# A change to a kernel

A Trainium2 kernel in raw Bass. Each change is traced through the code before it is run; then its result is given, and at the end why.

## The inputs

From the reference program:

~~~python
D_MODEL = 1024
BATCH = 1
SEQ = 256
DEPTH = 2
POOL_GROUPS = 4
POOL_GROUP_DIM = 128
POOL_WIDTH = POOL_GROUPS * POOL_GROUP_DIM
POOL_WINDOWS = (2, 4, 8, 16)
LRU_HEADS = 10
LRU_HEAD_DIM = 128
LRU_WIDTH = LRU_HEADS * LRU_HEAD_DIM
CONV_WIDTH = 4
LRU_C = 8.0
D_FF = 2816
EPS = 1e-6
IN_WIDTH = POOL_WIDTH + 2 * LRU_WIDTH + 2 * D_MODEL
GRID_W = 64
CTX_LEN = 256
N_MIXERS = 2
RMS_EPS = 1e-6
RW_HEAD = 64
RW_WIDTH = D_MODEL
RW_HEADS = RW_WIDTH // RW_HEAD
W_LORA = 64
A_LORA = 64
RW_IN_COLS = 4 * RW_WIDTH + 2 * (W_LORA + A_LORA)
RW_MIX_COLS = 3 * RW_WIDTH + 2 * (W_LORA + A_LORA)
GN_EPS = 64e-5
DA_HEADS = 8
DA_HEAD = 64
DA_VHEAD = 2 * DA_HEAD
DA_QW = DA_HEADS * 2 * DA_HEAD
DA_VW = DA_HEADS * DA_VHEAD
DA_GW = DA_VW
DA_IN_COLS = 2 * DA_QW + DA_VW + DA_GW
SUBLN_EPS = 1e-5
ROPE_THETA = 10000.0
ROPE_FREQS = DA_HEAD // 4
Q_BLOCK = 128
N_A = (DEPTH + 1) // 2
N_B = DEPTH // 2
_drawn_inputs = setup_inputs
def setup_inputs(seed=0):
    out = dict(first_inputs(seed))
    for name, value in second_inputs(seed + 1).items():
        if name != "x":
            out[name + "_2"] = value
    return out
def setup_inputs(seed=0):
    import zlib
    import numpy as np
    out = dict(_drawn_inputs(seed))
    spreads = {}
    factors = {'norm_ffn1': 4.375,
     'norm_mix': 3.768,
     'pool_b': 6.376,
     'conv_b': 3.109,
     'lru_b_a': 8.0,
     'lru_b_x': 8.0,
     'norm_ffn2': 5.512,
     'final_norm': 2.673,
     'norm_g_2': 6.323,
     'rw_w2_2': 64.0,
     'rw_a0_2': 6.805,
     'rw_a2_2': 7.511,
     'rw_ka_2': 2.861,
     'rw_gn_g_2': 64.0,
     'rw_gn_b_2': 64.0,
     'da_qn_2': 64.0,
     'da_kn_2': 64.0,
     'da_lam_2': 5.321,
     'da_subln_2': 64.0,
     'rw_kk_2': 8.0}
    for name, (base, spread) in spreads.items():
        noise = np.random.default_rng([zlib.crc32(name.encode()), seed]).standard_normal(out[name].shape)
        drawn = base * np.exp(spread * noise) if base else spread * noise
        out[name] = jnp.asarray(drawn.astype(out[name].dtype))
    for name, factor in factors.items():
        out[name] = (out[name] * factor).astype(out[name].dtype)
    return out
~~~

## The kernel

This version passes the check below. Parts that the changes do not touch are left out, as marked.

~~~python
import math
import numpy as np
import concourse.bass as bass
from concourse import mybir
F32 = mybir.dt.float32
ALU = mybir.AluOpType
ACT = mybir.ActivationFunctionType
AX_X = mybir.AxisListType.X
P = 128
D = 1024
DC = D // P
T = 256
EPS = 1e-6
LAYERS = 2
# ... lines 15 to 22 left out
SLOT_TILES = 16
RING = 5
BANKS = 8
def slots_of(tiles):
    return -(-tiles // (SLOT_TILES * RING)) * RING
MIXER_TILES = (PG + 2 * LH + 2 * DC) * DC + 2 * LH + PG + PG * DC + LH * DC + DC * DC
MIXER_PAD = -MIXER_TILES % SLOT_TILES
FIRST_TILES = 2 * 3 * FC * DC + MIXER_TILES + MIXER_PAD
FIRST_SLOTS = -(-LAYERS * FIRST_TILES // SLOT_TILES)
# ... lines 32 to 40 left out
PAIRS = D // (2 * HEAD)
# ... lines 42 to 53 left out
DA_HEADS = 8
GRID_W = 64
ROPE_FREQS = HEAD // 4
# ... lines 57 to 67 left out
LOADS_BEFORE_A = FIRST_SLOTS
SECOND_A_FROM = FIRST_SLOTS % RING
# ... lines 70 to 72 left out
RING_AT_REST = RING + LOADS_BEFORE_B
def part_left(ring_slot):
    return RING + LOADS_BEFORE_A + ring_slot - SECOND_A_FROM + 1
FIRST_PAIR_PARTS_LEFT = part_left(SECOND_A_FROM + SECOND_A_SLOTS - 3)
LAST_PART_LEFT = part_left(SECOND_A_FROM + SECOND_A_SLOTS - 5)
def landed_before(ring_part):
    return len(range(ring_part, LOADS_BEFORE_B, RING)) - (ring_part < RING_SHIFT)
def constants():
# ... lines 81 to 101 left out
    place = np.where((f // (2 * ROPE_FREQS) == 0)[:, None], (t // GRID_W)[None], (t % GRID_W)[None])
    angle = (place.astype(np.float32) * freq.astype(np.float32)[:, None]).astype(np.float32)
# ... lines 104 to 109 left out
    table.update(rope_turn=np.kron(np.eye(2), turn), rope_cos=np.tile(np.cos(angle), (2, 1)),
                 rope_sin=np.tile(np.sin(angle), (2, 1)))
# ... lines 112 to 123 left out
def down_plan():
    plan = []
    for i in range(DOWN_SLOTS):
        units = {}
        for place in range(QUADS):
            unit, pair = divmod(i * QUADS + place, DOWN_PAIRS)
            units.setdefault(unit, []).append((place, pair))
# ... lines 131 to 134 left out
class Order:
    def __init__(self, after=None, follow=None, **lanes):
# ... lines 137 to 140 left out
        self.place, self.taken_by = {}, {}
# ... lines 142 to 145 left out
    def add(self, name, by, lane="main"):
        self.lane_place[name] = lane, len(self.in_lane[lane])
        self.in_lane[lane].append(name)
        self.count[by] += 1
        self.taken_by[name] = by, self.count[by]
        self.place[name] = len(self.names)
        self.names.append(name)
    def take_earlier(self, name, passed):
        by, n = self.taken_by[name]
        self.taken_by[name] = by, n - len(passed)
        for one in passed:
            by, n = self.taken_by[one]
            self.taken_by[one] = by, n + 1
    def bank(self, name):
        lane, place = self.lane_place[name]
        return self.banks[lane][place % len(self.banks[lane])]
    def full(self, name):
        return self.full0 + self.place[name] + 1
    def taken(self, name):
        by, n = self.taken_by[name]
        return self.taken0[by] + n
    def one_round_before(self, name):
        lane, place = self.lane_place[name]
        names, banks = self.in_lane[lane], len(self.banks[lane])
        if place < banks:
# ... lines 171 to 174 left out
        else:
            name = names[place - banks]
# ... lines 177 to 241 left out
RKV_UNITS = 3 * DC // 2
# ... lines 243 to 245 left out
def second_a_order():
    o = Order(FIRST, follow={"late": "main", "side": "main"}, main=(0, 1, 2, 5, 6, 7), late=(), side=())
# ... lines 248 to 250 left out
    for u in range(RKV_UNITS):
# ... lines 252 to 258 left out
    for lane, banks in (("late", (0, 1, 2, 5)), ("side", (6, 7))):
        o.banks[lane] = sorted(banks, key=lambda bank: len(left) - 1 - left[::-1].index(bank))
    for m in range(3 * DC, 4 * DC):
        if m < 3 * DC + 2:
            kind = "wa"[m - 3 * DC]
            o.add((kind, 0, 0), "act", "side")
            o.add((kind, 0, 1), "act", "side")
        o.add(("rw_in", m), "act", "late")
        if m == 3 * DC + 1:
            o.add(("kk_norm", 0), "dve", "side")
# ... lines 269 to 273 left out
def scan_tiles(q, place):
    pair, g = divmod(q, GROUPS)
    inside, ahead, behind = 0 <= pair < PAIRS, pair + 1 < PAIRS, pair >= 1
# ... lines 277 to 285 stand in the diff
            names += [("bonus", pair, "dve")]
        if g == 3 and behind:
            names += [("o_norm", pair - 1, "dve")]
    if place == "end":
        if g == 0 and ahead:
            names += [("a", pair + 1, 0, "act"), ("a", pair + 1, 1, "act")]
        if g == 1 and behind:
            names += [("o_mean", pair - 1, "dve")]
        if g == 2 and behind:
            names += [("o_var", pair - 1, "act")]
        if g == 3 and pair + 2 < PAIRS:
            names += [("w", pair + 2, 0, "act"), ("w", pair + 2, 1, "act")]
# ... lines 298 to 303 stand in the diff
                o.add(tuple(name), by)
    return o
SCAN = scan_order()
ITEMS = tuple(("k", h) for h in range(DA_HEADS)) + tuple(("q", h) for h in range(DA_HEADS))
HALVES = 2 * DA_HEADS
def second_b_order():
# ... lines 310 to 314 left out
    for i, item in enumerate(ITEMS):
        o.add(item, "act")
        if i >= 1:
            o.add(("mean_square", i - 1), "act")
        if i >= 2:
# ... lines 320 to 325 stand in the diff
    o.add(("lam",), "act")
    o.add(("v_turned", 0), "act")
    for i in range(HALVES):
        o.add(("scores", i, 0), "act")
        o.add(("scores", i, 1), "act")
        if i >= 1:
            o.add(("probs_turned", i - 1), "act")
# ... lines 333 to 347 stand in the diff
    for i in range(1, HALVES):
        behind = [("probs_turned", i - 1)] + ([("v_turned", i // 2)] if i % 2 == 0 else [])
# ... lines 350 to 352 left out
SECOND_B = second_b_order()
class Semaphores:
    def __init__(self, nc):
        new = nc.alloc_semaphore
        self.first_half_landed = new("first_half_landed")
        self.slot_landed = [new(f"slot_landed_{r}") for r in range(RING)]
        self.bank_full = new("bank_full")
        self.slot_used = new("slot_used")
# ... lines 361 to 365 left out
        self.act_taken = new("act_taken")
        self.dve_chain = new("dve_chain")
# ... lines 368 to 410 left out
        self.lora_zeroed = new("lora_zeroed")
        self.lora_in = new("lora_in")
# ... lines 413 to 421 left out
        self.first_backward_ready = new("first_backward_ready")
# ... lines 423 to 438 left out
        self.g_ready = new("g_ready")
# ... lines 440 to 485 left out
class PeStream:
    def __init__(self, nc, pe, ring, psum, s):
        self.nc, self.pe, self.ring, self.psum, self.s = nc, pe, ring, psum, s
# ... lines 489 to 494 left out
    def wait_for_slot(self, slot):
        self.pe.wait_ge(self.s.slot_landed[slot % RING], (self.landed(slot % RING) + slot // RING + 1) * 16)
# ... lines 497 to 504 left out
    def product(self, name, moving, n=T, ready=None, out=None, last=True, amid=None):
        out = self.bank(name, n) if out is None else out
        for kc, rhs in enumerate(moving):
# ... lines 508 to 514 left out
            mm = self.nc.tensor.matmul(out, self.ring[:, slot % RING, i * P:(i + 1) * P], rhs,
# ... lines 516 to 518 left out
            elif self.to_release:
                mm.then_inc(self.s.slot_used, self.to_release)
# ... lines 521 to 525 left out
    def piece(self, out, rhs, start, stop):
# ... lines 527 to 529 left out
        mm = self.nc.tensor.matmul(out, self.ring[:, slot % RING, i * P:(i + 1) * P], rhs, start=start, stop=stop)
# ... lines 531 to 537 left out
    def finish(self, slots):
# ... lines 539 to 542 left out
        if left:
            self.pe.drain().then_inc(self.s.slot_used, left)
        self.to_release = 0
def build(nc, weights, ada_in, x_in, p1_in, lam_in, const_in, ctx_in, p2_in, c_in, lora_in, lam_vec_in, out):
    s = Semaphores(nc)
    psum = nc.alloc_psum_tensor("psum", [P, BANKS, 512], F32)
    ring = nc.alloc_sbuf_tensor("ring", [P, RING, SLOT_TILES * P], F32)
# ... lines 550 to 604 left out
    lora_of = second.take(2, 2, T2)
# ... lines 606 to 669 left out
    q_all, g_all = (rkv[:, (4 + i) * 4:(5 + i) * 4, :].rearrange("p a b -> p (a b)").rearrange("p (h t) -> p h t", t=T)
# ... lines 671 to 673 left out
    attn = Arena(arena, x_at).take(DA_HEADS, T)
    on_scan = Arena(arena, scan_at)
    squares, norms = on_scan.take(2, T2), on_scan.take(2, T2)
    v_feat = lora_of[:, 0, :, :]
    turned_sin = on_scan.take(T)
    maxima, sums = on_scan.take(2, 2), on_scan.take(2, 2)
    o_sums = on_scan.take(DA_HEADS, 2)
# ... lines 681 to 698 left out
    def direction(n, d, eng, tt, ts, link, t_):
# ... lines 700 to 702 left out
        eng.wait_ge(s.slot_used, RING_AT_REST if n else FIRST_PAIR_PARTS_LEFT)
# ... lines 704 to 715 left out
        done = s.first_backward_ready if eng_is_vector(n, d) else s.pair_ready
# ... lines 717 to 724 left out
    with nc.Block() as block:
        @block.sync
        def _(sp):
            for dst, src in ((x, x_in), (p1, p1_in)):
                sp.dma_start(dst, src).then_inc(s.loaded, 16)
            for i in range(LOADS_BEFORE_B):
                r = i % RING
                sp.wait_ge(s.slot_used, i + 1)
# ... lines 733 to 738 left out
            def load_b(i):
                r = (RING_SHIFT + i) % RING
                if i == 0:
                    sp.wait_ge(s.slot_used, RING_AT_REST)
# ... lines 743 to 753 left out
                else:
                    sp.wait_ge(s.slot_used, RING + LOADS_BEFORE_B + i - RING + 1)
# ... lines 756 to 781 left out
            for m in range(DC):
                sp.wait_ge(s.dve_taken, SECOND_B.taken(("da_out", m)))
# ... lines 784 to 786 left out
        def _(pe):
            st = PeStream(nc, pe, ring, psum, s)
            pe.sem_inc(s.slot_used, RING)
# ... lines 790 to 803 left out
            for lay in range(LAYERS):
                xgs = [xg[:, kc, :] for kc in range(DC)]
                def up(ffn, f, i):
# ... lines 807 to 809 left out
                    w = ring[:, slot % RING, :].rearrange("p (w q c) -> p w q c", w=4, q=QUADS)
# ... lines 811 to 813 left out
                    def block(bank, n, left, kind, right):
                        last = bank.shape[1] // P - 1
                        for pair in range(DC // 2):
                            mm = nc.tensor.matmul(bank[:, n * P:(n + 1) * P], left[:, kind, pair, :], right[:, pair, :],
                                                  start=(n == 0 and pair == 0), stop=(n == last and pair == DC // 2 - 1))
                            if st.to_release:
                                mm.then_inc(s.slot_used, st.to_release)
# ... lines 821 to 849 left out
                def down(ffn, f):
                    out_ = {}
                    for i, units in enumerate(DOWN_PLAN):
# ... lines 853 to 858 left out
                        w = ring[:, slot % RING, :].rearrange("p (w q c) -> p w q c", w=4, q=QUADS)
# ... lines 860 to 863 left out
                        for unit, pairs in units:
                            for bank, products in (("first", first), ("second", second)):
# ... lines 866 to 868 left out
                                for n, (left, kind, right) in enumerate(products):
                                    for place, pair in pairs:
                                        if unit == 0 and n == 0 and bank == "first":
                                            pe.wait_ge(s.forms_ready, f * DOWN_PAIRS + pair + 1)
                                        mm = nc.tensor.matmul(out_[name][:, n * P:(n + 1) * P], left[:, kind, place, :],
                                                              right[:, pair, :], start=(n == 0 and pair == 0),
                                                              stop=(n == len(products) - 1 and pair == DOWN_PAIRS - 1))
                                        if st.to_release:
                                            mm.then_inc(s.slot_used, st.to_release)
# ... lines 878 to 921 left out
            st.finish(FIRST_SLOTS)
            st.halved_slot = None
            st.start(SECOND_A)
            st.weights_from(lambda part: LOADS_BEFORE_A // RING, SECOND_A_FROM)
# ... lines 926 to 937 left out
            for c in range(2):
                st.k = at
                for i in range(2):
                    for kc in range(DC):
# ... lines 942 to 946 left out
                        mm = nc.tensor.matmul(lora_banks[i][:, c * T:(c + 1) * T], ring[:, slot % RING, tile_ * P:(tile_ + 1) * P],
# ... lines 948 to 959 left out
            def rkv_unit(u):
# ... lines 961 to 963 left out
                w = ring[:, slot % RING, :].rearrange("p (w q c) -> p w q c", w=4, q=QUADS)
                sum_ = sums_a[u % 2]
                t1, t2, t4, t3 = h_forms
                def block(out_, n, left, kind, right, closes):
                    for pair in range(DC // 2):
                        mm = nc.tensor.matmul(out_[:, n * T:(n + 1) * T], left[:, kind, pair, :], right[:, pair, :],
                                              start=(n == 0 and pair == 0), stop=(closes and pair == DC // 2 - 1))
                        if st.to_release:
                            mm.then_inc(s.slot_used, st.to_release)
# ... lines 973 to 993 left out
            for u in range(RKV_UNITS):
# ... lines 995 to 1012 left out
            def first_gram(q):
                pair, g = divmod(q, GROUPS)
                b = pair % 2
                if g == 0:
                    pe.wait_ge(s.pair_ready, pairs_ready(pair, 1))
                    if pair == 0 and q == 0:
                        pe.wait_ge(s.first_backward_ready, 1)
# ... lines 1020 to 1040 left out
            def lower_product(q, level):
                b = q % 2
                if level == 1:
                    pe.wait_ge(s.inverse_begun[b], q // 2 + 1)
                else:
                    pe.wait_ge(s.xy_taken[b], level_count(q, level - 1))
                for u in range(4):
                    for h in range(2):
                        mm = mm_(ps_t[b][halves[h], u, :], lt_all[halves[h], b, u, :], xy[halves[h], b, 0, u, :],
                                 start=True, stop=True)
                mm.then_inc(s.t_full[b], 1)
# ... lines 1052 to 1067 left out
            def low_rank(out_, kind, n, d):
                i, rows = 0 if kind == "w" else 1, halves[d]
                return mm_(out_, lora_w[rows, i, n, :], lora_of[rows, i, d, :], start=True, stop=True)
            def side(q, place):
                for name in scan_tiles(q, place):
                    kind, n = name[0], name[1]
                    name = name[:-1]
                    out_ = st.bank(name, T2)
                    if kind == "kv":
                        pe.wait_ge(s.gram_taken, q + 1)
                        pe.wait_ge(s.v_landed[q % 2], 4 * 16 * (q // 2 + 1))
                        for u in range(4):
                            jj, d = divmod(u, 2)
                            for h in range(2):
                                mm = mm_(out_[halves[h], u * HEAD:(u + 1) * HEAD], gram_at(q % 2, jj, d, h)[HEAD:P, 0:CHUNK],
                                         uv[HEAD:P, q % 2, u, h * HEAD:(h + 1) * HEAD], start=True, stop=True)
                    elif kind == "kk_norm":
                        mm = spread(out_, kk_root[:, n, :, :])
                    elif kind in ("w", "a"):
                        mm = low_rank(out_, *name)
                    elif kind == "o_mean":
                        pe.wait_ge(s.o_summed, n + 1)
                        mm = mm_(out_, mean_of_head, rkv[:, DC + n, :], start=True, stop=True)
                    elif kind == "o_var":
                        pe.wait_ge(s.o_squared, n + 1)
                        token_sums(out_, kk_sq)
                        continue
                    elif kind == "o_norm":
                        pe.wait_ge(s.o_inverse, n + 1)
                        mm = spread(out_, o_root)
                    elif kind == "bonus":
                        pe.wait_ge(s.bonus_in, n + 1)
                        mm = mm_(out_, same_head, tmp2, start=True, stop=True)
                    mm.then_inc(s.bank_full, 1)
# ... lines 1102 to 1143 left out
            pe.wait_ge(s.lora_in, 4)
# ... lines 1145 to 1153 left out
            first_gram(0)
            rw_in(4 * DC - 2)
# ... lines 1156 to 1172 stand in the diff
                    first_gram(q + 1)
                if k >= 0:
                    state_product(k)
                lower_product(q, 3)
# ... lines 1177 to 1182 left out
                side(q, "middle")
                lower_product(q, 4)
                if ahead:
                    lower_product(q + 1, 1)
# ... lines 1187 to 1189 left out
                if ahead:
                    next_inverse(q + 1, 1)
                lower_product(q, 5)
                if k >= 0:
                    solve(k + 1)
                side(q, "kv")
                if ahead:
                    lower_product(q + 1, 2)
# ... lines 1198 to 1200 left out
                side(q, "end")
                if ahead:
                    next_inverse(q + 1, 2)
            sb = PeStream(nc, pe, ring, psum, s)
            sb.start(SECOND_B)
            sb.weights_from(landed_before, RING_SHIFT)
            def rw_out(pieces):
                for kc, m in pieces:
                    pe.wait_ge(s.y_ready, kc + 1)
                    mm = sb.piece(psum[:, SECOND_B.bank(("rw_out", m)), :], gate[:, kc, :], kc == 0, False)
                    if sb.to_release:
                        mm.then_inc(s.slot_used, sb.to_release)
                        sb.to_release = 0
            def some(n, pieces):
                part, pieces[:n] = pieces[:n], []
                rw_out(part)
# ... lines 1217 to 1222 stand in the diff
                solve(k)
                some(4, pieces)
                out_and_state(k)
                some(4, pieces)
            some(4, pieces)
            pe.wait_ge(s.s_updated, 2 * TURNS + 1)
            pieces = [(kc, m) for kc in range(DC - 1) for m in (4, 5)]
            side(TURNS + 1, "end")
            some(4, pieces)
            side(TURNS + 2, "end")
            some(4, pieces)
            side(TURNS + 3, "middle")
            some(6, pieces)
            pe.wait_ge(s.dve_taken, SCAN.taken(("o_norm", PAIRS - 1)))
            pe.wait_ge(s.act_taken, SCAN.taken(("o_var", PAIRS - 1)))
            some(14, [(kc, m) for kc in range(DC - 1) for m in (6, 7)])
            pe.wait_ge(s.y_ready, DC)
            mean_squares = [psum[:, SECOND_B.bank(("da_mean_square", c)), 0:T] for c in range(2)]
# ... lines 1241 to 1248 left out
            for m in range(DC):
                mm = sb.piece(psum[:, SECOND_B.bank(("rw_out", m)), :], gate[:, DC - 1, :], False, True)
# ... lines 1251 to 1268 left out
            for c in range(2):
                sb.k = at
                for h in range(2):
                    for kc in range(DC):
# ... lines 1273 to 1277 left out
                        mm = mm_(first_banks[h][:, c * T:(c + 1) * T], ring[:, slot % RING, i * P:(i + 1) * P],
# ... lines 1279 to 1291 left out
            def half_of_v(h, half):
                out_ = v_bank[h % 2] if half else sb.bank(("v", h), T2)
                v_bank[h % 2] = out_
                for kc in range(half * 4, half * 4 + 4):
# ... lines 1296 to 1298 left out
                    elif sb.to_release:
                        mm.then_inc(s.slot_used, sb.to_release)
                        sb.to_release = 0
            def turned_v_of(h):
                pe.wait_ge(s.act_taken, SECOND_B.taken(("v", h)))
# ... lines 1304 to 1307 left out
            def gate_of(h):
                sb.product(("g", h), [h2[:, kc, T:] for kc in range(DC)])
# ... lines 1310 to 1314 left out
            def turned_probs(i):
                pe.wait_ge(s.probs_ready, i + 1)
                out_ = sb.bank(("probs_turned", i), T2)
# ... lines 1318 to 1320 left out
            def attend(h):
                pe.wait_ge(s.act_taken, SECOND_B.taken(("probs_turned", 2 * h + 1)))
# ... lines 1323 to 1326 left out
            def sums_of_o(h):
                pe.wait_ge(s.o_squared2, h + 1)
                out_ = sb.bank(("o_sums", h), 2)
# ... lines 1330 to 1332 left out
            def scale_of_o(h):
                pe.wait_ge(s.o_scales, 1)
                out_ = sb.bank(("o_scale", h))
                for c in range(2):
                    mm = mm_(out_[:, c * P:(c + 1) * P], o_sums[:, h, c:c + 1].to_broadcast([P, P]), identity,
                             start=True, stop=True)
                mm.then_inc(s.bank_full, 1)
# ... lines 1340 to 1345 stand in the diff
            pe.wait_ge(s.lam_in, 1)
            mm_(sb.bank(("lam",), 2), mean_of_d[0:HEAD, :], lam_cols[0:HEAD, 0:2], start=True, stop=True)\
                .then_inc(s.bank_full, 1)
            turned_v_of(0)
            for i in range(HALVES):
                if i == 0:
                    pe.wait_ge(s.turned_in, DA_HEADS + 1)
                elif i % 2 == 0:
                    pe.wait_ge(s.turned_in, DA_HEADS + i // 2 + 1)
                scores(i)
                if i >= 1:
                    turned_probs(i - 1)
# ... lines 1358 to 1383 stand in the diff
                for m in range(4):
# ... lines 1385 to 1392 stand in the diff
            sb.finish(RING_SHIFT + SECOND_B_SLOTS)
        @block.scalar
        def _(act):
            act.wait_ge(s.loaded, 2 * 16)
            act.wait_ge(s.tables_ready, 1)
            for lay in range(LAYERS):
# ... lines 1399 to 1412 left out
                def feed_forward(ffn, no):
# ... lines 1414 to 1419 left out
                    def gate_of(j):
                        if j < PLAIN:
                            act.wait_ge(s.dve_taken, FIRST.taken((lay, ffn, "a", j)))
                        else:
                            act.wait_ge(s.gate_in, f * UP_UNITS + j - PLAIN + 1)
                        nc.scalar.activation(sa[:, j % 2, :], ta[:, j % 2, :], ACT.Silu).then_inc(s.gate_silu, 1)
                    for j in range(PLAIN - 1):
                        gate_of(j)
                    if f == 0:
# ... lines 1429 to 1431 left out
                        nc.scalar.activation(c_vecs, c_vecs, ACT.Silu).then_inc(s.c_silu, 1)
                    for i in range(UP_UNITS):
                        gate_of(i + PLAIN - 1)
# ... lines 1435 to 1443 left out
                    gate_of(FC - 1)
# ... lines 1445 to 1503 left out
            for u in range(RKV_UNITS):
# ... lines 1505 to 1520 left out
                if u == RKV_UNITS - 2:
                    act.wait_ge(s.act_taken, SECOND_A.taken(("kk_sums", PAIRS - 1)))
                    nc.scalar.activation(kk_root, kk_root, ACT.Sqrt, bias=eps[:, 1:2]).then_inc(s.kk_rooted, 1)
                if u == RKV_UNITS - 1:
                    act.wait_ge(s.mixed, 2)
                    act.wait_ge(s.lora_zeroed, 1)
                    for i in range(2):
                        for d, rows in enumerate((slice(0, HEAD), slice(HEAD, P))):
                            nc.scalar.activation(lora_of[rows, i, d, :], lora_lo[rows, i, :],
                                                 ACT.Copy if i else ACT.Tanh).then_inc(s.lora_in, 1)
            def take_gate(m):
                act.wait_ge(s.bank_full, SECOND_A.full(("rw_in", m)))
                nc.scalar.activation(gate[:, m - 3 * DC, :], psum[:, SECOND_A.bank(("rw_in", m)), :],
                                     ACT.Silu).then_inc(s.act_taken, 1)
            def scan_tile(*name):
                order = SECOND_A if name in SECOND_A.place else SCAN
# ... lines 1537 to 1546 left out
            def take_gates(kind, n):
                if kind == "w" and n >= 1:
                    act.wait_ge(s.bonus_in, n)
                i, dst, scale, bias = (0, w_of(n), DECAY / 2, eps[:, 4:5]) if kind == "w" else (1, a_of(n), 0.5, eps[:, 5:6])
                order = SCAN if n else SECOND_A
                for d in range(2):
                    src = scan_tile(kind, n, d).rearrange("p (s t) -> p s t", s=2)
                    if d == 1:
                        src = src[:, :, ::-1]
                    at = (2 * i + d) * DC + n
                    nc.scalar.activation(dst[:, d, :].rearrange("p (s t) -> p s t", s=2), src, ACT.Tanh,
                                         scale=0.5, bias=half_b[:, at:at + 1]).then_inc(s.act_taken, 1)
                act.wait_ge(s.act_taken, order.taken((kind, n, 1)))
                nc.scalar.activation(dst, dst, ACT.Identity, scale=scale, bias=bias).then_inc(s.wa_ready, 1)
            def side_head(q):
# ... lines 1562 to 1568 left out
                if g == 3 and pair >= 1:
                    src = scan_tile("o_var", pair - 1)[:, 0:8].rearrange("p (c h) -> p c h", h=2)
                    if pair >= 2:
                        act.wait_ge(s.dve_taken, SCAN.taken(("o_norm", pair - 2)))
                    nc.scalar.activation(o_root, src, ACT.Sqrt, bias=eps[:, 2:3],
# ... lines 1574 to 1581 stand in the diff
                names = scan_tiles(q, "end")
                for kind in ("w", "a"):
                    if names and names[0][0] == kind:
                        take_gates(kind, names[0][1])
# ... lines 1586 to 1614 left out
            take_gates("w", 0)
            take_gates("a", 0)
            act.wait_ge(s.slot_used, LAST_PART_LEFT)
# ... lines 1618 to 1620 left out
            take_gate(3 * DC + 1)
            for m in range(3 * DC + 2, 4 * DC - 1):
                take_gate(m)
# ... lines 1624 to 1629 stand in the diff
                if k >= 0:
                    take_u(k)
                take_inverse(q, 3)
# ... lines 1633 to 1636 left out
                if ahead:
# ... lines 1638 to 1644 left out
                if ahead:
# ... lines 1646 to 1654 left out
            def tile_b(*name, n=T2):
                act.wait_ge(s.bank_full, SECOND_B.full(name))
                return psum[:, SECOND_B.bank(name), 0:n]
            for m in range(DC):
                act.wait_ge(s.ctx_added, m + 1)
                nc.scalar.activation(sq2[:, m, 0:T], xx[:, m, 0:T], ACT.Square).then_inc(s.out_squared, 1)
                act.wait_ge(s.dve_taken, SECOND_B.taken(("rw_out", m)))
                nc.scalar.activation(sq2[:, m, T:], xx[:, m, T:], ACT.Square).then_inc(s.out_squared, 1)
            def root_of(c):
                nc.scalar.activation(norm_buf[:, c * T:(c + 1) * T], tile_b("da_mean_square", c, n=T), ACT.Sqrt,
# ... lines 1665 to 1672 left out
            def root_of_item(i):
                n = T2 if ITEMS[i][0] == "k" else T
                src = tile_b("mean_square", i, n=n)
# ... lines 1676 to 1678 left out
            for i, (kind, h) in enumerate(ITEMS):
                x_all, n = (k_all, T2) if kind == "k" else (q_all, T)
                src = tile_b(kind, h, n=n)
# ... lines 1682 to 1686 left out
            def take_v(h):
                nc.scalar.activation(v_feat[:, h % 2, :], tile_b("v", h), ACT.Copy).then_inc(s.act_taken, 1)
            def take_v_turned(h):
                nc.scalar.activation(v_tok[:, h, :, :], tile_b("v_turned", h).rearrange("p (c e) -> p c e", c=4),
                                     ACT.Copy).then_inc(s.act_taken, 1)
            def take_probs_turned(i):
                h, qb = divmod(i, 2)
                nc.scalar.activation(probs_t[:, h % 2, :, qb * P:(qb + 1) * P],
                                     tile_b("probs_turned", i).rearrange("p (c q) -> p c q", c=4),
                                     ACT.Copy).then_inc(s.act_taken, 1)
            def take_g(h):
                nc.scalar.activation(g_all[:, h, :], tile_b("g", h, n=T), ACT.Copy).then_inc(s.act_taken, 1)
            def square_o(h):
                act.wait_ge(s.dve_taken, SECOND_B.taken(("o", h)))
# ... lines 1701 to 1706 stand in the diff
            for i in range(HALVES):
                if i >= 4 and i % 2 == 0:
# ... lines 1709 to 1714 left out
                for c in range(2):
                    nc.scalar.activation(probs[:, i % 2, c, :], tile_b("scores", i, c), ACT.Exp,
                                         bias=maxima[:, i % 2, c:c + 1], scale=SCALE,
                                         accum_out=sums[:, i % 2, c:c + 1]).then_inc(s.act_taken, 1)
# ... lines 1719 to 1742 stand in the diff
            link = Chain(pool, s.pool_chain)
            pool.wait_ge(s.slot_landed[2], 16)
# ... lines 1745 to 1822 left out
            pool.dma_start(lora_w, lora_in).then_inc(s.lora_loaded, 16)
# ... lines 1824 to 1846 left out
            pool.wait_ge(s.first_backward_ready, 1)
            bonus_input(0)
            for q in range((PAIRS + 1) * GROUPS):
                pair, g = divmod(q, GROUPS)
                n, was = pair + 1, pair - 1
                ahead, behind = n < PAIRS, was >= 0
                if g == 1:
# ... lines 1854 to 1857 left out
                    if ahead:
# ... lines 1859 to 1861 left out
                if g == 2 and ahead:
# ... lines 1863 to 1870 left out
        def _(dve):
# ... lines 1872 to 1907 left out
            def sum_slot(slot, before, sums_):
                dve.wait_ge(s.slot_landed[slot % RING], (slot // RING + 1) * 16)
                if before is not None:
                    dve.wait_ge(s.slot_used, RING + before + 1)
                w = ring[:, slot % RING, :].rearrange("p (w c) -> p w c", w=4)
# ... lines 1913 to 2138 left out
            def sum_rkv(u):
                slot = FIRST_SLOTS + 1 + u
# ... lines 2141 to 2170 left out
                dve.wait_ge(s.act_taken, SECOND_A.taken(("rw_in", 4 * DC + i)))
                mix(i, i, lora_lo[:, i, :], 3 * DC + i)
            for u in range(RKV_UNITS):
# ... lines 2174 to 2179 stand in the diff
                dve.wait_ge(s.bank_full, SECOND_A.full(("rkv", u, "p7")))
                tt(y_of_rkv, v_, p7[:, 0:T], ALU.add).then_inc(s.dve_taken, 1)
# ... lines 2182 to 2189 stand in the diff
                    nc.vector.reciprocal(kk_root, kk_root).then_inc(s.kk_inverse, 1)
                dve.wait_ge(s.bank_full, SECOND_A.full(("rkv", u, "p23")))
# ... lines 2192 to 2205 left out
            dve.wait_ge(s.slot_used, LAST_PART_LEFT)
# ... lines 2207 to 2261 left out
            def turn_squares(q):
                pair, g = divmod(q, GROUPS)
                if g == 0:
                    dve.wait_ge(s.pair_ready, pairs_ready(pair, 1))
                if q >= 1:
                    dve.wait_ge(s.squares_spilled[(q - 1) % 2], 4 * 16 * ((q - 1) // 2 + 1))
                stream, at = g // 2, g % 2 * 2 * CHUNK
                for d in range(2):
                    nc.vector.transpose(
                        squares_turned[:, 0:4, d::2, :].rearrange("p c u j -> p u c j"),
                        bk[:, pair % 2, d, 2 * g:2 * g + 2, :].rearrange("p u (c j) -> p u c j", j=SQUARE))
                    values = rkv[:, 2 * DC + pair, stream * T:(stream + 1) * T]
                    values = (values if d == 0 else values[:, ::-1])[:, at:at + 2 * CHUNK]
                    ins = nc.vector.transpose(
                        squares_turned[:, 4:6, d::2, :].rearrange("p c u j -> p u c j"),
                        values.rearrange("p (u c j) -> p u c j", u=2, c=2))
                ins.then_inc(s.squares_turned, 1)
# ... lines 2279 to 2296 left out
            def update_state(k):
# ... lines 2298 to 2302 left out
                    nc.vector.memset(s_state, 0.0).then_inc(s.s_updated, 1)
                    return
# ... lines 2305 to 2316 stand in the diff
                if k >= 0:
                    take_z(k)
                mask_lower(q, 3)
                invert_deviation(q)
                if ahead and q >= 1:
# ... lines 2322 to 2327 left out
                if ahead:
# ... lines 2329 to 2335 left out
                if ahead:
                    mask_lower(q + 1, 2)
                    turn_squares(q + 1)
# ... lines 2339 to 2347 left out
            def tile_b(*name, n=T2):
                return full2(SECOND_B, name, n)
            def take_b(ins, *name, wait=True):
                take2(SECOND_B, ins, name, wait)
            link(ts(subln, p2_col("subln", 0), 1.0 - LAM_INIT, None, ALU.mult))
            tt(lam_cols[0:HEAD, 0:2], lam_vec[0:HEAD, 0::2], lam_vec[0:HEAD, 1::2], ALU.mult).then_inc(s.lam_in, 1)
            def add_gated(m, c):
                part = slice(c * T, (c + 1) * T)
                return stt(xx[:, m, part], psum[:, SECOND_B.bank(("rw_out", m)), part], mod[:, 0, 2 * DC + m, c:c + 1],
                           xx[:, m, part], ALU.mult, ALU.add)
            for m in range(DC):
                dve.wait_ge(s.bank_full, SECOND_B.full(("rw_out", m)))
                add_gated(m, 0).then_inc(s.ctx_added, 1)
                take_b(add_gated(m, 1), "rw_out", m, wait=False)
            dve.wait_ge(s.dve_taken, SECOND_B.taken(("rw_out", DC - 1)))
            for c in range(2):
                part = slice(c * T, (c + 1) * T)
                dve.wait_ge(s.act_taken, SECOND_B.taken(("da_mean_square", c)))
# ... lines 2366 to 2371 left out
            for i in range(len(ITEMS) + 1):
                if i < len(ITEMS):
                    kind, h = ITEMS[i]
                    x_all, n = (k_all, T2) if kind == "k" else (q_all, T)
                    dve.wait_ge(s.act_taken, SECOND_B.taken(("mean_square", i)))
# ... lines 2377 to 2380 left out
                if i >= 1:
                    kind, h = ITEMS[i - 1]
                    x_ = k_all[:, h, T:T2] if kind == "k" else q_all[:, h, :]
                    src = tile_b("turned", i - 1, n=T)
# ... lines 2385 to 2388 left out
            dve.wait_ge(s.act_taken, SECOND_B.taken(("lam",)))
            link(tt(lam_cols[:, 4:5], lam_cols[:, 3:4], lam_cols[:, 2:3], ALU.subtract))
            link(ts(lam_cols[:, 5:6], lam_cols[:, 4:5], LAM_INIT, None, ALU.subtract))
            def take_output(h):
                take_b(nc.vector.tensor_copy(attn[:, h, :], tile_b("o", h, n=T)), "o", h, wait=False)
            for i in range(HALVES):
                b = i % 2
                for c in range(2):
                    link(nc.vector.tensor_reduce(maxima[:, b, c:c + 1], tile_b("scores", i, c), AX_X, ALU.max))
# ... lines 2398 to 2400 left out
                dve.wait_ge(s.act_taken, SECOND_B.taken(("scores", i, 1)))
# ... lines 2402 to 2406 left out
            take_output(DA_HEADS - 1)
            dve.wait_ge(s.o_rooted, 1)
# ... lines 2409 to 2415 stand in the diff
                take_b(stt(xx[:, m, T:], src, mod[:, 1, 2 * DC + m, 1:2], xx[:, m, T:], ALU.mult, ALU.add),
                       "da_out", m, wait=False)
# ... lines 2418 to 2426 left out
def kernel(**inputs):
# ... lines 2428 to 2460 left out
    parts.append(np.zeros((FIRST_SLOTS * SLOT_TILES - LAYERS * FIRST_TILES, P, P), np.float32))
# ... lines 2462 to 2465 left out
    parts += [second]
    da_in = tiles(a["da_in_2"][0])
# ... lines 2468 to 2474 stand in the diff
    stream = np.ascontiguousarray(stream.reshape(-1, SLOT_TILES, P, P).transpose(0, 2, 1, 3)).reshape(
        -1, P, SLOT_TILES * P)
# ... lines 2477 to 2503 left out
~~~

## The check

Each version is built for the chip and then run in the instruction-level simulator with its race detector on. The run must end, and the outputs must be finite and agree with the reference within bounds. A version can fail by a data race, a semaphore race, a deadlock, NaN or inf, wrong values, a read of memory that it has not written, or a refusal by the build. The simulator fills memory that was never written with NaN and refuses most reads of bytes that still belong to an earlier tile.

## Change 1, to the kernel above

~~~diff
--- before.py
+++ after.py
@@ -277,9 +277,9 @@
     if place == "kv":
         return [(place, q, "act")] if inside else []
     names = []
+    if place == "ahead":
+        names += [("w", 1, 0, "act"), ("w", 1, 1, "act")]
     if place == "middle":
-        if q == 0:
-            names += [("w", 1, 0, "act"), ("w", 1, 1, "act")]
         if g == 0 and ahead:
             names += [("kk_norm", pair + 1, "dve")]
         if g == 1 and inside:
@@ -298,6 +298,8 @@
     return names
 def scan_order():
     o = Order(SECOND_A, main=(6, 7))
+    for *name, by in scan_tiles(0, "ahead"):
+        o.add(tuple(name), by)
     for q in range((PAIRS + 1) * GROUPS):
         for place in PLACES:
             for *name, by in scan_tiles(q, place):
@@ -320,6 +322,7 @@
             o.add(("turned", i - 2), "dve")
     last = len(ITEMS) - 1
     o.add(("mean_square", last), "act")
+    o.add(("g", 0), "act")
     o.add(("turned", last - 1), "dve")
     o.add(("v", 0), "act", "values")
     o.add(("turned", last), "dve")
@@ -333,15 +336,15 @@
         if i >= 2 and i % 2 == 0:
             o.add(("v_turned", i // 2), "act")
         if i >= HALVES - 2:
-            o.add(("g", i - HALVES + 2), "act")
+            o.add(("g", i - HALVES + 3), "act")
         elif i % 2 == 1:
             o.add(("v", i // 2 + 1), "act", "values")
         if i >= 2 and i % 2 == 0:
             o.add(("o", i // 2 - 1), "dve")
         if i >= 3 and i % 2 == 1:
             o.add(("o_sums", (i - 3) // 2), "act")
-    for name in (("g", 2), ("probs_turned", HALVES - 1), ("g", 3), ("o", DA_HEADS - 1), ("g", 4), ("o_sums", DA_HEADS - 1),
-                 ("g", 5), ("g", 6), ("o_scale", 0), ("o_scale", 1), ("g", 7), *(("o_scale", h) for h in range(2, DA_HEADS))):
+    for name in (("g", 3), ("probs_turned", HALVES - 1), ("g", 4), ("o", DA_HEADS - 1), ("g", 5), ("o_sums", DA_HEADS - 1),
+                 ("g", 6), *(("o_scale", h) for h in range(4)), ("g", 7), *(("o_scale", h) for h in range(4, DA_HEADS))):
         o.add(name, "dve" if name[0] in ("o", "o_scale") else "act")
     for m in range(DC):
         o.add(("da_out", m), "dve", "values" if m == 3 else "main")
@@ -1156,17 +1159,19 @@
             lower_product(0, 1)
             last_gate = st.bank(("rw_in", 4 * DC - 1), T2)
             for kc in range(DC):
-                if kc == DC // 2:
+                if kc == 2:
                     next_inverse(0, 1)
+                if kc == 6:
+                    lower_product(0, 2)
                 mm = st.piece(last_gate, h2[:, kc, :], kc == 0, kc == DC - 1)
             mm.then_inc(s.bank_full, 1)
-            lower_product(0, 2)
             assert st.k == SECOND_A_FROM * SLOT_TILES + SECOND_A_TILES
             st.finish(SECOND_A_FROM + SECOND_A_SLOTS)
             st.start(SCAN)
             first_gram(1)
             next_inverse(0, 2)
             st.all_banks_empty(SCAN)
+            side(0, "ahead")
             for q in range(TURNS):
                 ahead, k = q + 1 < TURNS, 2 * (q - 1)
                 if ahead and q >= 1:
@@ -1217,6 +1222,7 @@
             pe.wait_ge(s.xy_taken[1], level_count(TURNS - 1, LEVELS - 1))
             pe.wait_ge(s.gram_taken, TURNS)
             pieces = [(kc, m) for kc in range(DC - 1) for m in range(4)]
+            some(2, pieces)
             for k in (2 * TURNS - 2, 2 * TURNS - 1):
                 state_product(k)
                 some(4, pieces)
@@ -1340,6 +1346,7 @@
             v_bank, last = [None, None], len(ITEMS) - 1
             half_of_v(0, 0)
             mean_square_of(last)
+            gate_of(0)
             turned(last - 1)
             half_of_v(0, 1)
             turned(last)
@@ -1358,26 +1365,25 @@
                 if i >= 2 and i % 2 == 0:
                     turned_v_of(i // 2)
                 if i >= HALVES - 2:
-                    gate_of(i - HALVES + 2)
+                    gate_of(i - HALVES + 3)
                 else:
                     half_of_v(i // 2 + 1, i % 2)
                 if i >= 2 and i % 2 == 0:
                     attend(i // 2 - 1)
                 if i >= 3 and i % 2 == 1:
                     sums_of_o((i - 3) // 2)
-            gate_of(2)
+            gate_of(3)
             turned_probs(HALVES - 1)
-            gate_of(3)
+            gate_of(4)
             attend(DA_HEADS - 1)
-            gate_of(4)
+            gate_of(5)
             sums_of_o(DA_HEADS - 1)
-            gate_of(5)
             gate_of(6)
-            scale_of_o(0)
-            scale_of_o(1)
+            for h in range(4):
+                scale_of_o(h)
             gate_of(7)
-            scale_of_o(2)
-            scale_of_o(3)
+            for h in range(4, DA_HEADS):
+                scale_of_o(h)
             outs = [sb.bank(("da_out", m)) for m in range(4)]
             for kc in range(DC):
                 pe.wait_ge(s.attn_ready, kc + 1)
@@ -1385,8 +1391,6 @@
                     mm = sb.piece(outs[m], attn[:, kc, :], kc == 0, kc == DC - 1)
                     if kc == DC - 1:
                         mm.then_inc(s.bank_full, 1)
-                if 4 + kc < DA_HEADS:
-                    scale_of_o(4 + kc)
             for m in range(4, DC):
                 sb.product(("da_out", m), [attn[:, h, :] for h in range(DA_HEADS)])
             assert sb.k == RING_SHIFT * SLOT_TILES + SECOND_B_TILES
@@ -1574,8 +1578,6 @@
                                          scale=1.0 / HEAD).then_inc(s.act_taken, 1)
             def side_middle(q):
                 pair, g = divmod(q, GROUPS)
-                if q == 0:
-                    take_gates("w", 1)
                 if g == 1 and pair + 1 < PAIRS:
                     exponentials(pair + 1, 1)
             def side_tail(q):
@@ -1624,6 +1626,7 @@
             take_inverse(0, 1)
             take_gate(4 * DC - 1)
             take_inverse(0, 2)
+            take_gates("w", 1)
             for q in range(TURNS):
                 ahead, k = q + 1 < TURNS, 2 * (q - 1)
                 side_head(q)
@@ -1701,6 +1704,7 @@
                 nc.scalar.activation(squares[:, h % 2, 0:T], attn[:, h, :], ACT.Square).then_inc(s.o_squared2, 1)
             def take_o_sums(h):
                 nc.scalar.activation(o_sums[:, h, :], tile_b("o_sums", h, n=2), ACT.Copy).then_inc(s.act_taken, 1)
+            take_g(0)
             take_v(0)
             nc.scalar.activation(lam_cols[:, 2:4], tile_b("lam", n=2), ACT.Exp, scale=float(D)).then_inc(s.act_taken, 1)
             take_v_turned(0)
@@ -1719,24 +1723,22 @@
                 if i >= 3 and i % 2 == 1:
                     square_o((i - 3) // 2)
                 if i >= HALVES - 2:
-                    take_g(i - HALVES + 2)
+                    take_g(i - HALVES + 3)
                 elif i % 2 == 1:
                     take_v(i // 2 + 1)
             take_o_sums(DA_HEADS - 2)
-            take_g(2)
+            take_g(3)
             take_probs_turned(HALVES - 1)
-            take_g(3)
+            take_g(4)
             square_o(DA_HEADS - 1)
-            take_g(4)
+            take_g(5)
             take_o_sums(DA_HEADS - 1)
             act.wait_ge(s.act_taken, SECOND_B.taken(("o_sums", DA_HEADS - 1)))
             nc.scalar.activation(o_sums, o_sums, ACT.Sqrt, bias=eps[:, 3:4], scale=float(D // P)).then_inc(s.o_rooted, 1)
-            take_g(5)
-            take_g(6)
-            nc.scalar.activation(g_all[:, 0:4, :], g_all[:, 0:4, :], ACT.Silu).then_inc(s.g_ready, 1)
-            take_g(7)
-            act.wait_ge(s.act_taken, SECOND_B.taken(("g", 7)))
-            nc.scalar.activation(g_all[:, 4:8, :], g_all[:, 4:8, :], ACT.Silu).then_inc(s.g_ready, 1)
+            act.wait_ge(s.act_taken, SECOND_B.taken(("g", 5)))
+            nc.scalar.activation(g_all[:, 0:6, :], g_all[:, 0:6, :], ACT.Silu).then_inc(s.g_ready, 1)
+            for h in (6, 7):
+                nc.scalar.activation(g_all[:, h, :], tile_b("g", h, n=T), ACT.Silu).then_inc(s.act_taken, 1)
         @block.gpsimd
         def _(pool):
             tt, ts = nc.gpsimd.tensor_tensor, nc.gpsimd.tensor_scalar
@@ -2174,6 +2176,9 @@
                 p16, p7, p23, p45 = (psum[:, SECOND_A.bank(("rkv", u, bank)), :] for bank in UNIT_BANKS)
                 p1_, v_ = p1_and_v[:, 0:T], p1_and_v[:, T:]
                 first_, second_ = shift_pad[:, 0, :, 1:T + 1], shift_pad[:, 1, :, 1:T + 1]
+                if u == RKV_UNITS - 1:
+                    dve.wait_ge(s.slot_used, RING + FIRST_SLOTS + u + 1)
+                    nc.vector.memset(lora_of, 0.0).then_inc(s.lora_zeroed, 1)
                 dve.wait_ge(s.rkv_p1, u + 1)
                 tt(v_, p1_, p16[:, T:], ALU.add).then_inc(s.dve_taken, 1)
                 dve.wait_ge(s.dve_taken, SECOND_A.taken(("rkv", u, "p16")))
@@ -2182,8 +2187,6 @@
                 if u + 1 < RKV_UNITS:
                     sum_rkv(u + 1)
                 else:
-                    dve.wait_ge(s.slot_used, RING + FIRST_SLOTS + u + 1)
-                    nc.vector.memset(lora_of, 0.0).then_inc(s.lora_zeroed, 1)
                     link(nc.vector.memset(restart, 1.0))
                     link(nc.vector.memset(restart[:, ::CHUNK], 0.0))
                     dve.wait_ge(s.kk_rooted, 1)
@@ -2305,12 +2308,13 @@
                 link(tt(s_state, psum[:, 0, 384:512].rearrange("p (u t) -> p u t", u=2), s_state, ALU.add))
                 tt(s_state, s_state, p_end[:, pair % 2, :, step:step + 1].to_broadcast([P, 2, HEAD]),
                    ALU.mult).then_inc(s.s_updated, 1)
+            dve.wait_ge(s.lora_in, 4)
+            dve.wait_ge(s.first_backward_ready, 1)
+            turn_squares(0)
             begin_inverse(0)
             mask_lower(0, 1)
             mask_lower(0, 2)
             begin_inverse(1)
-            dve.wait_ge(s.lora_in, 4)
-            turn_squares(0)
             for q in range(TURNS):
                 ahead, k = q + 1 < TURNS, 2 * (q - 1)
                 side_head(q)
@@ -2409,7 +2413,10 @@
             nc.vector.reciprocal(o_sums, o_sums).then_inc(s.o_scales, 1)
             for h in range(DA_HEADS):
                 take_b(stt(attn[:, h, :], attn[:, h, :], subln, tile_b("o_scale", h, n=T), ALU.mult, ALU.mult), "o_scale", h)
-                dve.wait_ge(s.g_ready, h // 4 + 1)
+                if h < 6:
+                    dve.wait_ge(s.g_ready, 1)
+                else:
+                    dve.wait_ge(s.act_taken, SECOND_B.taken(("g", h)))
                 tt(attn[:, h, :], attn[:, h, :], g_all[:, h, :], ALU.mult).then_inc(s.attn_ready, 1)
             for m in range(DC):
                 src = tile_b("da_out", m, n=T)
@@ -2468,7 +2475,8 @@
     rw_out, da_out = tiles(a["rw_out_2"][0]), tiles(a["da_out_2"][0])
     third = np.concatenate([t_.reshape(-1, P, P) for t_ in (
         *(rw_out[m0:m1, :DC - 1].transpose(1, 0, 2, 3) for m0, m1 in ((0, 4), (4, 6), (6, 8))), rw_out[:, DC - 1],
-        da_in[DC:2 * DC], da_in[:DC], da_in[2 * DC:], da_out[:4].transpose(1, 0, 2, 3), da_out[4:])])
+        da_in[DC:2 * DC], da_in[:DC], da_in[2 * DC, :4], da_in[3 * DC], da_in[2 * DC, 4:], da_in[2 * DC + 1:3 * DC],
+        da_in[3 * DC + 1:], da_out[:4].transpose(1, 0, 2, 3), da_out[4:])])
     assert len(third) == SECOND_B_TILES
     parts += [third]
     stream = np.concatenate(parts)
~~~

### Trace

1. The diff, hunk by hunk.
   - `scan_tiles`: the two ("w", 1) tiles move from "middle" of q = 0 to a new place "ahead". `scan_order` adds them first, on lane main, banks 6 and 7.
   - `second_b_order`: ("g", 0) goes in after the last mean_square. The g indices in the loop rise by one, and the closing tuple is re-ordered.
   - PE, last gate: `next_inverse(0, 1)` at kc 2, `lower_product(0, 2)` at kc 6, then `side(0, "ahead")`.
   - PE tail: `some(2, pieces)` first. PE second_b: `gate_of(0)` early, gates renumbered, scales regrouped.
   - ACT: `take_gates("w", 1)` before the turn loop; `take_g(0)` early; one Silu over g 0 to 5; g 6 and 7 get Silu straight from PSUM.
   - DVE: the memset of `lora_of` moves to the top of the last unit; `turn_squares(0)` moves before `begin_inverse(0)`; the o_scale loop waits on new counts.
   - Host: the weight stream is permuted.

2. Weight stream against PE. PE now takes v0 kc 0..3, g0 kc 0..7, v0 kc 4..7, then v1..v7, g1..g7. DA_IN_COLS is 4096, so `da_in` has 32 row blocks: q 0..7, k 8..15, v 16..23, g 24..31. The host gives `da_in[2 * DC, :4]` (16, four tiles), `da_in[3 * DC]` (24, eight tiles), `da_in[2 * DC, 4:]`, 17..23, 25..31. That equals PE's order, and the tile count is unchanged, so both asserts on it hold.

3. bank_full order around g0. PE's increments: mean_square(15), g0, turned(14), v0 (on its second half), turned(15). The order list reads the same. The open v0 group sits in lane "values" and g0 in "main". Does g0's `start` clear v0's has_written bits? The Trainium skill's page on PSUM limits that to the bank written, so it does so only if the banks are equal. The lane split is printed, though the bank tuples are left out. ACT takes mean_square(15), g0, v0, lam, v_turned(0), the same sequence as the order's "act" adds.

4. Early write of `g_all[:, 0, :]`. These bytes are the first half of rkv row 20, the values of pair 4 in the scan. `turn_squares` reads that row; the scan is finished before rw_out, and g0 comes after the k and q items. `q_all`, rows 16..19 of the same tensor, is already being rewritten by then. No printed later reader uses row 20 as v.

5. Loop and tail indices. At i = 14, `gate_of(1)`; at i = 15, `gate_of(2)`. ACT: `take_g(1)`, `take_g(2)`. Then PE: g3, probs 15, g4, o7, g5, o_sums 7, g6, scales 0..3, g7, scales 4..7. The tuple gives exactly these. ACT takes g3, probs 15, g4, g5, o_sums 7, g6, g7, also the order of its adds. All of g 0..7 are produced once.

6. Can the regrouped scales deadlock? Take six main banks as a trial (the count is left out). From g3 as 0: o_scale 0 is 7 and needs probs 15; o_scale 3 is 10 and needs g5; g7 is 11 and needs o_sums 7; o_scale 4 needs g6; o_scale 7 needs o_scale 2; da_out 0 needs o_scale 3. ACT takes g6 after the big Silu, which waits only for its own g5. DVE takes o_scale 0 after full and then waits g_ready 1, which ACT gives before g6. No predecessor lies behind a later PE instruction, so there is no cycle.

7. The gate values. Silu over `g_all[:, 0:6, :]` follows `act.wait_ge(s.act_taken, SECOND_B.taken(("g", 5)))`, which covers g0..g5, all ACT writes. DVE h = 0..5 waits g_ready 1. h = 6, 7 wait `SECOND_B.taken(("g", h))`, incremented by the very Silu that writes the row. g_ready now reaches 1 only; no printed waiter asks for 2. Silu from PSUM to SBUF is a legal ACT operand pair.

8. The "ahead" tiles. `scan_tiles(0, "ahead")` returns only w(1, 0) and w(1, 1). PE issues them after `st.all_banks_empty(SCAN)`, so banks 6 and 7 are free. ACT's order is `take_gate(4 * DC - 1)`, `take_inverse(0, 2)`, w 1, ahead of kv(0), and matches. Its wait `bonus_in` ≥ 1 comes from Pool's `bonus_input(0)`, placed just after `first_backward_ready`; nothing printed there needs ACT's later work. That count also keeps the `w_of(1)` write behind pair 0's readers as before, and bank_full puts it after `st.finish`.

9. Products inside the last gate's group. Does PE at kc 6 wait for something that needs the gate? `lower_product(0, 2)` waits for xy_taken at level 1, from ACT `take_inverse(0, 1)`, which stands before `take_gate(4 * DC - 1)`. DVE `mask_lower(0, 1)` needs only the earlier products. So there is no circle. If `ps_t[0]` shared the gate's bank, its start would clear the has_written bits of the partial sums. That map is left out; `lower_product(0, 1)` runs just before the gate's group, and DVE must read its result while the group is open, which argues for distinct banks.

10. `some(2, pieces)`. There are 28 pieces: 2 + 24 + 2, since the last `some(4)` finds two. Nothing is lost before `pieces` is rebuilt. The first two write the banks of rw_out 0 and 1 before `state_product(2 * TURNS - 2)`. The lines in front, `xy_taken[1]` at LEVELS - 1 and `gram_taken` at TURNS, free inverse and gram banks; y_ready 1 is long met. The bank tuple itself is left out.

11. The memset of `lora_of`, u = 11. The wait is RING + FIRST_SLOTS + 12: slots through FIRST_SLOTS + 11 used. Unit u's slot is FIRST_SLOTS + 1 + u, so this is unit 10's slot. PE's release can ride on unit 11's first matmul, and unit 11's later sums come from `sum_rkv(11)`, run by DVE in u = 10. No deadlock. The same wait guards the same bytes; the move only passes the p16 and p7 adds, whose overlap with `lora_of` is not printed.

12. `turn_squares(0)`. Before, it followed `begin_inverse(1)`, hence PE's `first_gram(1)`, after the last gate. That implied order is lost. Its own reads need both directions of `bk`: pair_ready is waited inside, and the added `first_backward_ready` covers the backward one. `lora_in` 4 is kept before the write into `squares_turned`. DVE has already passed `LAST_PART_LEFT`. Does `squares_turned`, or the landing place of its spill, share bytes with ring parts or `h2` that the last gate still reads? The addresses and the spill's waits are left out, and nothing printed shows an overlap. No deadlock: pair_ready is what `first_gram(0)` needs too.

13. Weighing. Stream, orders, counts and gates agree throughout. The riskiest access is the early `turn_squares(0)` write. It is closed for its inputs by `dve.wait_ge(s.first_backward_ready, 1)` and for `lora_lo` by `dve.wait_ge(s.lora_in, 4)`; a race through an unseen alias remains the chief doubt. The forecast is a pass.

Verdict before the run: it passes the check (chance of passing: 73 in 100).

### Result

The version passed the check. It also gave the right result on a Trainium2 chip.

## Why change 1 passed

A near version failed with a data race:

~~~text
RaceCondition: Single-core race (core 0)
READ(ring) without proper synchronization with prior op WRITE(ring) which is DVE instruction #2111, but this READ is only synchronized with DVE instructions through #2110.
Prior Instruction I-22976 : DVE TensorTensor wait:S[dve_chain]>=636 out=[dt.float32@ring_set+3136:[[10240, 128], [128, 8], [1, 64]]] in=[dt.float32@arena_set+41678:[[42900, 128], [1, 512]], dt.float32@arena_set+4166:[[42900, 128], [1, 512]]] op=AluOpType.mult  update:S[first_backward_ready]++1
Current Instruction I-22981 : DVE StreamTranspose out=[dt.float32@arena_set+40174:[[42900, 128], [64, 2], [128, 4], [1, 32]]] in=[dt.float32@ring_set+3072:[[10240, 128], [1, 256]]] 
~~~

From that version to this one:

~~~diff
--- before.py
+++ after.py
@@ -2310,4 +2310,5 @@
                    ALU.mult).then_inc(s.s_updated, 1)
             dve.wait_ge(s.lora_in, 4)
+            dve.wait_ge(s.first_backward_ready, 1)
             turn_squares(0)
             begin_inverse(0)
~~~

The place most easily broken is `turn_squares(0)`, moved ahead of `begin_inverse(0)`. Inside it, `dve.wait_ge(s.pair_ready, pairs_ready(pair, 1))` covers only part of pair 0, because `done = s.first_backward_ready if eng_is_vector(n, d) else s.pair_ready` gives the vector engine's own direction another semaphore. PE needs both as well: `first_gram(0)` waits for `pair_ready` and for `first_backward_ready`.

Before the move, `begin_inverse(0)` and `begin_inverse(1)` stood in front; likely their wait on PE's product, made after that PE wait, ordered the write transitively. Their bodies are left out.

The near version lacks only `dve.wait_ge(s.first_backward_ready, 1)`. Its message names the pair: a DVE TensorTensor writes ring and updates `S[first_backward_ready]++1`; a DVE StreamTranspose reads ring, synchronized through #2110 when #2111 is the writer. Writer and reader sit on the same engine.

The deciding rule, whose first half the VectorE page and the message bear out: program order alone on DVE does not make a read after a write safe; for the race detector a semaphore wait or an explicit drain is needed. The added line waits on exactly the increment that the writer carries.

The trace in hindsight. The forecast was right. Step 12 decided it: it saw that the order through `first_gram` was lost and that `first_backward_ready` covers the backward direction. Step 4 is false where it says that the scan is finished before rw_out: `some(2, pieces)` and the `some(4, pieces)` calls issue rw_out products before and between the last `state_product`, `solve` and `out_and_state` calls, as step 10 partly says. Its conclusion stands, because `gate_of(0)` comes after all of them in PE's stream. The near version's message confirms the hazard that step 12 closed. The pass settles, for the simulator, the doubts about an alias of `squares_turned` (step 12), the bytes passed by the memset (step 11) and the bank maps of steps 9 and 10. Steps 3, 9, 10, 11 and 12 rested partly on left-out lines; step 6 used a trial count of six main banks.

To carry over. When a DVE read is moved ahead of instructions that waited on another engine, check that every producer of its operand, DVE itself included, is still covered, directly or transitively, by a semaphore wait or an explicit drain before the read.
